# A change to a kernel

A Trainium2 kernel in Tile. Each change is traced through the code before it is run; then its result is given, and at the end why.

## The inputs

From the reference program:

~~~python
D_MODEL = 1024
BATCH = 1
SEQ = 512
DEPTH = 1
CTX_LEN = 256
GRID_W = 64
ROPE_BASE = 10000.0
NORM_EPS = 1e-6
DA_HEADS = 4
DA_QK_DIM = 64
DA_V_DIM = 2 * DA_QK_DIM
DA_WIDTH = DA_HEADS * DA_V_DIM
Q_BLOCK = 128
GLA_HEADS = 4
GLA_K_DIM = 64
GLA_V_DIM = 128
GLA_WIDTH = GLA_HEADS * GLA_V_DIM
GLA_GATE_RANK = 16
GLA_GATE_TAU = 16.0
GLA_CHUNK = 64
MIX_WIDTH = DA_WIDTH + GLA_WIDTH
IN_PROJ_SIZES = (DA_HEADS * 2 * DA_QK_DIM, DA_HEADS * 2 * DA_QK_DIM, DA_WIDTH,
                 GLA_HEADS * GLA_K_DIM, GLA_HEADS * GLA_K_DIM, GLA_WIDTH, GLA_WIDTH,
                 GLA_GATE_RANK, GLA_GATE_RANK)
IN_PROJ_DIM = sum(IN_PROJ_SIZES)
N_GROUPS = 4
EXPERTS_PER_GROUP = 8
N_EXPERTS = N_GROUPS * EXPERTS_PER_GROUP
TOP_K = 2
EXPERT_HIDDEN = 512
DISPATCH_BLOCK = 128
DEPTH_2 = 2
D_FF = 2816
FFN_RES_SCALE = 0.5
A_HEADS = 8
A_HEAD_DIM = 64
A_PATTERNS = ((128, 1), (512, 4), (2048, 16))
A_BLOCK = 128
B_HEADS = 4
B_HEAD_DIM = 128
B_CONV = 4
B_CHUNK = 64
C_GROUPS = 4
def setup_inputs(seed=0):
    out = dict(first_inputs(seed))
    for name, value in second_inputs(seed + 1).items():
        if name != "x":
            out[name + "_2"] = value
    return out
def setup_inputs(seed=0):
    import zlib
    import numpy as np
    out = dict(_drawn_inputs(seed))
    spreads = {}
    factors = {'norm_mix_g': 3.892,
     'da_lambda': 6.947,
     'da_subln_g': 36.155,
     'gla_gate_b': 3.247,
     'gla_norm_g': 8.0,
     'router_group_b': 44.168,
     'router_expert_b': 29.824,
     'odd_conv_b_2': 3.826,
     'odd_d_skip_2': 9.578,
     'norm_ffn_g': 8.0}
    for name, (base, spread) in spreads.items():
        noise = np.random.default_rng([zlib.crc32(name.encode()), seed]).standard_normal(out[name].shape)
        drawn = base * np.exp(spread * noise) if base else spread * noise
        out[name] = jnp.asarray(drawn.astype(out[name].dtype))
    for name, factor in factors.items():
        out[name] = (out[name] * factor).astype(out[name].dtype)
    return out
~~~

## The kernel

This version passes the check below. Parts that the changes do not touch are left out, as marked.

~~~python
from contextlib import ExitStack
import concourse.bass as bass
import concourse.tile as tile
from concourse import mybir
F32 = mybir.dt.float32
F32R = mybir.dt.float32r
I32 = mybir.dt.int32
AF = mybir.ActivationFunctionType
OP = mybir.AluOpType
AX = mybir.AxisListType
PSUM = bass.MemoryType.PSUM
EPS = 1e-6
D = 1024
KD = D // 128
# ... lines 15 to 17 left out
def const_array():
# ... lines 19 to 21 left out
    same = (p // 64) == (f // 64)
    parts = {"ident": p == f, "ones": np.ones((128, 128)), "bones": same, "bup": same & (p <= f),
             "blo": same & (p >= f), "up": p <= f, "sup": p < f}
    parts["iota8"] = np.arange(8)[None, :] - 8.0 + 0 * p
    parts["iota32"] = np.arange(32)[None, :] + 0.0 * p
    parts["slotcol"] = np.arange(16)[None, :] * 128.0 + p + 1
    parts["iota256"] = np.arange(256)[None, :] + 1.0 + 0 * p
    parts["neg"] = np.where(p > f, -1e30, 0.0)
    for s in range(6):
        b = 1 << s
        parts[f"lev{s}"] = (p // (2 * b) == f // (2 * b)) & (p // b % 2 == 0) & (f // b % 2 == 1)
    d = p + 384 - np.arange(512)[None, :]
    c = ((d >= 0) & (d <= 128)).astype(np.float64) + ((d >= 0) & (d % 4 == 0)) + ((d >= 0) & (d % 16 == 0))
    parts["lnc"] = 8 * np.where(c > 0, np.log(np.maximum(c, 1)), -1e30)
    arrs, n = [], 0
    for k, v in parts.items():
# ... lines 38 to 42 left out
    live = [[0, n, g] for g, n in streams]
# ... lines 44 to 56 left out
class Env:
# ... lines 58 to 63 left out
        at = (self.nc.sbuf_base + 31) // 32 * 32
# ... lines 65 to 77 left out
        self.held = {}
        self.low = heap
        self.zone = 16
        self.tmp = ctx.enter_context(tc.tile_pool(name="tmp", bufs=3))
        self.ps = ctx.enter_context(tc.tile_pool(name="ps", bufs=1, space=PSUM))
# ... lines 83 to 114 left out
    def g(self, name, dt=F32, n=1, brief=False):
# ... lines 116 to 119 left out
        for i in range(lo, hi - n + 1):
            if all(i + k in self.free_at for k in range(n)):
# ... lines 122 to 125 left out
                if best is None or age < best[0]:
                    best = (age, i)
        if best is None and brief and lo:
            return self.g(name, dt, n)
        assert best is not None, (name, n, sorted(self.free_at), [(v[1], v[3]) for v in self.held.values()])
# ... lines 131 to 135 left out
        self.held[id(ap)] = (ap, i, n, name)
        return ap
    def free(self, *aps):
        self.clock += 1
        for ap in aps:
            _, i, n, _ = self.held.pop(id(ap))
            for k in range(n):
                self.free_at[i + k] = self.clock
    def small(self, shape, name, dt=F32, bufs=2):
        return self.tmp.tile(shape, dt, name=name, bufs=bufs)
# ... lines 146 to 174 left out
    def bank(self, which="mm"):
        s = self.sets[which]
        s.append(s.pop(0))
        return self.ps.tile([128, 512], F32, tag=f"b{s[-1]}", name="bank", bufs=1)
    def aux(self):
        return self.bank("aux")
# ... lines 181 to 186 left out
    def lend(self, n, after=0):
# ... lines 188 to 193 left out
    def used_w(self, *views):
        for v in views:
            for i, (w, ap) in enumerate(self.lent):
                if w is v:
# ... lines 198 to 200 left out
    def load_w(self, src, kt, w, ring=None):
# ... lines 202 to 211 left out
        if ap is not None:
# ... lines 213 to 234 left out
        at.raw, at.split = v, split
# ... lines 236 to 298 left out
    def sum_squares(self, src, junk, parts=1):
        nc = self.nc
        ss = self.small([128, parts], "n_ss", bufs=4)
        w = src.shape[1] // parts
        for c in range(parts):
# ... lines 304 to 313 left out
    def norm_rows(self, src, gain=None, ss=None, xn=None):
        nc = self.nc
        if ss is None:
# ... lines 317 to 319 left out
        if gain is None:
# ... lines 321 to 380 left out
    at = E.load_split(w[:, c0:c0 + 256], KD, 256)
    for m in range(2):
        bank = E.bank()
# ... lines 384 to 387 left out
    at = E.load_split(w[:, c0:c0 + 128], KD, 128)
    bank = E.bank()
# ... lines 390 to 392 left out
    at = E.load_split(w[:, c0:c0 + 256], KD, 256, pw=256)
    for i in range(NT // 2):
        bank = E.bank()
# ... lines 396 to 400 left out
def conv4(E, bank, col, bias=0.0):
    nc = E.nc
    cv, th = E.g("cv"), E.g("th")
    nc.scalar.activation(cv, bank, AF.Identity, scale=col(3), bias=bias)
# ... lines 405 to 411 left out
    E.nc.scalar.activation(out, x, AF.Tanh, scale=0.5)
    E.nc.vector.scalar_tensor_tensor(out, out, 1.0, x, op0=OP.add, op1=OP.mult)
# ... lines 414 to 420 left out
def proj_32(E, bank, at, xh, xl):
    for k in range(KD):
        for x in (xh, xl):
            E.nc.tensor.matmul(bank[:64], at(k), x[:, k, :], start=k == 0 and x is xh, stop=k == KD - 1 and x is xl)
def proj_halves(E, jobs, xh, xl):
    for a, b in ((0, 256), (256, 512)):
        (at, banks), rest = jobs[0], jobs[1:]
        proj_32(E, banks[0][:, a:b], at, xh[:, :, a:b], xl[:, :, a:b])
        for at, banks in rest:
# ... lines 430 to 432 left out
class Ffn:
    def __init__(self, E, wg, wu, wd):
        self.E, self.wg, self.wu, self.wd = E, wg, wu, wd
# ... lines 436 to 439 left out
    def product(self, pg, pu, acts, view):
        E, nc = self.E, self.E.nc
        s = E.g("f_silu")
        nc.scalar.activation(s, pg, AF.Silu)
        nc.vector.tensor_tensor(s, s, pu, op=OP.mult)
# ... lines 445 to 447 left out
    def start(self, xh, xl):
        E = self.E
        acts = [[E.g("ah", F32R, 2), E.g("al", F32R, 2)] for m in range(2)]
        ws = [self.first, None]
        for a, b in ((0, 256), (256, 512)):
            banks = [[E.bank() if a == 0 else E.aux() for w in range(2)] for m in range(2)]
            for cc in range(2):
                if ws[cc] is None:
# ... lines 456 to 466 left out
        E, nc = self.E, self.E.nc
# ... lines 468 to 521 left out
class Even:
    def __init__(self, E, a):
        self.E, self.w, self.wout = E, a["even_w_in"], a["even_w_out"]
        self.a = a
    def preload(self):
        E = self.E
        self.first = [E.load_32(self.w[:, 3592 - 128:3592], pool=True), E.load_split(self.w[:, 2048:2304], KD, 256, pool=True)]
    def scalars(self, bank):
        E, nc, a = self.E, self.E.nc, self.a
# ... lines 531 to 565 left out
    def qkv(self, j, names, out):
        for nm in names:
            i0 = {"q": 0, "k": 4, "v": 8}[nm] + 2 * j
            yield from proj_T(self.E, self.w, 1536 + i0 * 128, self.xh, self.xl,
                              lambda m, bank: self.conv(nm, j, m, bank, out))
    def conv(self, nm, j, m, bank, out):
        cw = self.a["even_conv_cols"]
        i = {"q": 0, "k": 4, "v": 8}[nm] + 2 * j + m
        out[nm, m] = conv4(self.E, bank, lambda k: cw[:, k * 12 + i:k * 12 + i + 1])
    def start(self):
        E = self.E
# ... lines 577 to 587 left out
        E, nc = self.E, self.E.nc
# ... lines 589 to 597 left out
    def prep(self, h, q, k, v):
        E, nc = self.E, self.E.nc
        st = {}
        aux = lambda: E.bank(f"B{h % 2}")
# ... lines 602 to 609 left out
        pg = aux()
        for t in range(NT):
            nc.tensor.matmul(blk(pg, t), self.g[:, t, h:h + 1].to_broadcast([128, 128]), E.c("bup"),
                             start=True, stop=True)
        dt, qd = E.g("dt"), E.g("qd")
        for t in range(NT):
            nc.vector.tensor_scalar(blk(dt, t), blk(pg, t), self.gc[:, t, h:h + 1], 0.0, op0=OP.subtract, op1=OP.min)
        nc.scalar.activation(qd, pg, AF.Exp)
# ... lines 618 to 692 left out
        pu, pw = aux(), aux()
        for t in range(NT):
            nc.tensor.matmul(blk(pu, t), blk(y, t), blk(vb, t), start=True, stop=True)
# ... lines 696 to 698 left out
        nc.scalar.copy(vb, pu)
# ... lines 700 to 704 left out
        E, nc = self.E, self.E.nc
# ... lines 706 to 749 left out
        E, nc = self.E, self.E.nc
# ... lines 751 to 758 left out
    def finish(self, j):
        E, nc = self.E, self.E.nc
        sts, o, zg = self.pair(j), self.od, self.zg
# ... lines 762 to 792 left out
        E, nc = self.E, self.E.nc
# ... lines 794 to 805 left out
        E, nc = self.E, self.E.nc
# ... lines 807 to 851 left out
    def run(self, x, y, done, preload, before_out):
        E = self.E
# ... lines 854 to 857 left out
        E.nc.gpsimd.tensor_scalar(self.hw, self.hw, 0.5, None, op0=OP.mult)
        out = self.start()
        E.banks(mm=(0, 1), S=(0, 1), T=(2, 3, 4), B=(5, 6, 7), B0=(2, 3, 4), B1=(5, 6, 7))
# ... lines 861 to 864 left out
        nxt = {}
        weave((self.scan(self.pair(0)), 8), (chain(self.qkv(1, "kvq", nxt), self.gate(0)), 8))
        weave((self.finish(0), 2), (prep(2, nxt), 12), (prep(3, nxt), 12), (chain(self.gate(1), self.attn_proj(1)), 8))
        E.free(*x)
        weave((self.scan(self.pair(1)), 8), (self.attention(0), 24))
        E.banks(mm=(6, 7), S=(0, 1), T=(2, 3, 4), B=(5,))
        weave((self.attention(1), 18), (self.finish(1), 3), (out_part(E, self.wout, self.o, y, (0, 4)), 4))
        E.free(rare)
        E.banks(mm=range(0, 4), aux=range(4, 8))
        before_out()
        drain(out_part(E, self.wout, self.o, y, (2, 6), preload, done))
    def pair(self, j):
        return self.st[2 * j], self.st[2 * j + 1]
def out_part(E, w, o, y, first, preload=None, done=None):
# ... lines 879 to 904 left out
class Odd:
    def __init__(self, E, a):
        self.E, self.a, self.w = E, a, a["odd_w_in"]
    def preload(self):
        E = self.E
# ... lines 910 to 912 left out
        E = self.E
# ... lines 914 to 921 left out
        E, nc, a = self.E, self.E.nc, self.a
# ... lines 923 to 979 left out
    def group_BC(self, g, bT=None, cT=None):
        E, nc = self.E, self.E.nc
        if bT is None:
# ... lines 983 to 998 left out
    def quad_in(self, q, banks=None):
        E, nc = self.E, self.E.nc
        cw, cb = self.a["odd_conv_cols"], self.a["odd_conv_bias"]
        x = [E.g("x") for i in range(2)]
        xv = [t.rearrange("p (a c) -> p a c", a=2) for t in x]
        def evac(m, bank):
# ... lines 1005 to 1009 left out
            for i2 in range(2):
                nc.scalar.copy(xv[i2][:, :, m * 128:(m + 1) * 128],
                               p[:, i2 * 256:i2 * 256 + 256].rearrange("p (a c) -> p a c", a=2))
            E.free(cv)
        if banks is None:
# ... lines 1015 to 1026 left out
        E, nc = self.E, self.E.nc
# ... lines 1028 to 1110 left out
    def group_out(self, g, y, acc, done, preload=None):
        E, nc = self.E, self.E.nc
# ... lines 1113 to 1132 left out
        nxt = normed(0)
        for t in range(NT):
            oh, ol = nxt
            if t < NT - 1:
                nxt = normed(t + 1)
# ... lines 1138 to 1152 left out
    def run(self, x, acc, done, preload, before_out):
        E = self.E
        self.xh, self.xl = (t.rearrange("p (k t) -> p k t", k=KD) for t in x)
        self.start()
        E.banks(mm=(0, 1), aux=(2, 3), Q=(4, 5, 6, 7))
# ... lines 1158 to 1165 left out
        for g in range(4):
# ... lines 1167 to 1170 left out
            nxt = [E.g("yo") for t in range(NT)]
            weave((self.quad(2 * g + 1, y), 10), (ahead(g + 1), 6))
            prev, y = y, nxt
        weave((self.quad(7, y), 10), (self.group_out(2, prev, acc, done), 4))
        E.free(self.ac, self.idr, self.scal_ap)
        E.banks(mm=range(0, 4), aux=range(4, 8))
# ... lines 1177 to 1190 left out
class Mixer1:
    def __init__(self, E, a):
        self.E, self.a, self.w = E, a, a["w_in"]
    def mod_start(self):
        E, nc, a = self.E, self.E.nc, self.a
# ... lines 1196 to 1209 left out
        E, nc = self.E, self.E.nc
        bank = E.bank("M")
# ... lines 1212 to 1231 left out
        E, nc = self.E, self.E.nc
# ... lines 1233 to 1246 left out
        self.E.nc.sync.dma_start(t, bass.AP(tensor=d.tensor, offset=d.offset, ap=[[0, 128], [1, 1024]]))
        return t
    def inputs_start(self):
        E, nc, a = self.E, self.E.nc, self.a
# ... lines 1251 to 1272 left out
        E, nc = self.E, self.E.nc
# ... lines 1274 to 1284 left out
    def proj_T(self, c0, ncol, lat, ctx, at=None):
        E = self.E
        at = at or E.load_split(self.w[:, c0:c0 + ncol], KD, ncol)
        for m in range(ncol // 128):
            ms = (m * 128, m * 128 + 128)
            if lat is not None:
# ... lines 1291 to 1294 left out
            if ctx is not None:
# ... lines 1296 to 1300 left out
        E = self.E
        at = E.load_split(self.w[:, c0:c0 + 256], KD, 256, pw=256)
# ... lines 1303 to 1313 left out
        E = self.E
# ... lines 1315 to 1320 left out
        E, nc, a = self.E, self.E.nc, self.a
# ... lines 1322 to 1331 left out
        at = E.load_32(self.w[:, 3104 - 128:3104])
# ... lines 1333 to 1346 left out
        E, nc = self.E, self.E.nc
# ... lines 1348 to 1356 left out
        E, nc = self.E, self.E.nc
# ... lines 1358 to 1382 left out
    def gla_chain(self, d, ft, o):
        E, nc = self.E, self.E.nc
        tri = E.c("bup" if d == 0 else "blo")
        gs = self.gates[d]
        aux = lambda: E.bank(f"g{ft}")
# ... lines 1388 to 1391 left out
        for part, n, t0 in ((0, LC, 0), (1, NT, LC)):
# ... lines 1393 to 1397 left out
            banks.append((p, n * 128, part))
# ... lines 1399 to 1401 left out
        for p, w, part in banks:
            nch = w // 64
            c0 = 0 if part == 0 else 4
# ... lines 1405 to 1411 left out
            src = self.kc[:, ft * L:(ft + 1) * L] if part == 0 else self.kl[ft]
            nc.gpsimd.tensor_tensor(ke[:, :w], ke[:, :w], src, op=OP.mult)
            if part == 1:
# ... lines 1415 to 1422 left out
            o0 = 0 if part == 0 else L
# ... lines 1424 to 1438 left out
    def gla_states(self, d, ft, kt, ebl, qd, sc, o, aux):
        E, nc = self.E, self.E.nc
        order = list(range(12)) if d == 0 else [3, 2, 1, 0] + list(range(11, 3, -1))
        hs = [E.g("hist", brief=True) for i in range(2)]
        at = lambda c: blk(hs[c // 4], c % 4)
# ... lines 1444 to 1446 left out
        for i in range(0, 11, 4):
# ... lines 1448 to 1457 left out
            for i2 in steps:
                c, nxt = order[i2], order[i2 + 1]
                Sn = at(nxt - 4) if nxt >= 4 else blk(gst, i2 % 3)
# ... lines 1461 to 1484 left out
        E = self.E
# ... lines 1486 to 1494 left out
        E, nc = self.E, self.E.nc
# ... lines 1496 to 1517 left out
        E, nc = self.E, self.E.nc
# ... lines 1519 to 1523 left out
        E, nc, a = self.E, self.E.nc, self.a
# ... lines 1525 to 1547 left out
        E, nc = self.E, self.E.nc
# ... lines 1549 to 1557 left out
        E, nc = self.E, self.E.nc
# ... lines 1559 to 1572 left out
    def da_start(self):
        E, nc = self.E, self.E.nc
        zero = E.g("zero")
        nc.gpsimd.memset(zero, 0.0)
        self.qm = [[E.g("qm", F32R) for part in range(2)] for m in range(2)]
# ... lines 1578 to 1583 left out
        E = self.E
# ... lines 1585 to 1589 left out
        E, nc = self.E, self.E.nc
# ... lines 1591 to 1658 left out
    def out_part(self, ops, part, gt, h):
        E, nc = self.E, self.E.nc
        w = self.a["w_out"]
        r0 = part * 512
        ch = [E.load_split(w[r0 + k * 128:r0 + (k + 2) * 128, :], 2, D, pw=512) for k in range(0, 4, 2)]
        for t in range(NT):
            tt = slice(t * 128, (t + 1) * 128)
            if part == 0:
                h.append(E.g("h", n=2))
                nc.sync.dma_start(h[t], self.a["x"][0][tt, :])
            for c in range(2):
# ... lines 1670 to 1675 left out
                (nc.vector if part and t == NT - 1 else nc.gpsimd).tensor_tensor(h[t][:, cs], h[t][:, cs], y, op=OP.add)
# ... lines 1677 to 1681 left out
        E, nc, a = self.E, self.E.nc, self.a
        E.banks(mm=range(0, 4), aux=range(4, 7), M=(7,))
# ... lines 1684 to 1697 left out
        E.banks(mm=(0, 1), S=(2, 3, 4), T=(5, 6), aux=(5, 6), M=(7,))
# ... lines 1699 to 1703 left out
        E.banks(mm=(6, 7), aux=(0, 1, 2, 3, 4, 5))
        weave((self.gla_gates(), 7), (self.gla_q(), 2))
        E.borrow(3, 0)
        E.banks(mm=(6, 7), aux=(6, 7), g0=(0, 1, 2), g1=(3, 4, 5))
# ... lines 1708 to 1716 left out
        E.banks(mm=range(0, 4), aux=range(4, 8))
# ... lines 1718 to 1730 left out
CAP = 64
class Moe:
    ONCE = 4
    def __init__(self, E, a):
        self.E, self.a = E, a
    def bcast_rows(self, name, cols):
        E, nc = self.E, self.E.nc
# ... lines 1738 to 1744 left out
        E, nc = self.E, self.E.nc
# ... lines 1746 to 1753 left out
        E, nc, a = self.E, self.E.nc, self.a
# ... lines 1755 to 1775 left out
        E, nc = self.E, self.E.nc
# ... lines 1777 to 1779 left out
        self.tmp, self.cut = E.carve("rtmp", 4)
# ... lines 1781 to 1803 left out
    def route(self, lg):
        E, nc = self.E, self.E.nc
        io4, io8, io32 = E.c("iota8")[:, 0:4], E.c("iota8"), E.c("iota32")
        sm = lambda name, n=None: self.cut([128, NT] if n is None else [128, NT, n])
# ... lines 1808 to 1827 left out
        nc.vector.tensor_reduce(m2, es, axis=AX.X, op=OP.max)
        self.first_hot(o2, es, m2, 8, io8, "8")
        w0, w1 = kp(), kp()
        nc.vector.tensor_tensor(m2, m2, m1, op=OP.subtract)
        nc.scalar.activation(m2, m2, AF.Exp)
        nc.vector.tensor_scalar(w0, m2, 1.0, None, op0=OP.add)
        nc.vector.reciprocal(w0, w0)
        nc.vector.tensor_tensor(w0, w0, gs, op=OP.mult)
        nc.vector.tensor_tensor(w1, w0, m2, op=OP.mult)
        self.ws = (w0, w1)
        sh = [128, 2 * NT, 32]
        ee = self.cut(sh)
        for i, o in enumerate((o1, o2)):
            nc.vector.tensor_tensor(ee[:, i * NT:(i + 1) * NT, :].rearrange("p t (g e) -> p t g e", g=4),
                                    og.unsqueeze(3).to_broadcast([128, NT, 4, 8]),
                                    o.unsqueeze(2).to_broadcast([128, NT, 4, 8]), op=OP.mult)
        et, run = self.cut([128, NT, 32]), self.cut([128, NT + 1, 32])
        nc.gpsimd.memset(run[:, 0, :], 0.0)
        nc.vector.tensor_tensor(et, ee[:, 0:NT, :], ee[:, NT:2 * NT, :], op=OP.add)
        for t in range(NT):
            nc.vector.tensor_tensor(run[:, t + 1, :], run[:, t, :], et[:, t, :], op=OP.add)
        flat = lambda v: v.rearrange("p t e -> p (t e)")
        p = E.aux()
        nc.tensor.matmul(p[:, 0:128], E.c("sup"), flat(et), start=True, stop=False)
        nc.tensor.matmul(p[:, 0:128], E.ones, flat(run[:, 0:NT, :]), start=False, stop=True)
        p2 = E.aux()
        nc.tensor.matmul(p2[:, 0:32], E.ones, run[:, NT, :], start=True, stop=True)
        e, r = self.cut([128, 2 * NT]), self.cut([128, 2 * NT])
        prod = [self.cut(sh) for i in range(2)]
        nc.vector.tensor_tensor(prod[0], ee, io32.unsqueeze(1).to_broadcast(sh), op=OP.mult)
        nc.vector.tensor_reduce(e, prod[0], axis=AX.X, op=OP.add)
        nc.vector.tensor_scalar(e, e, float(CAP), 1.0, op0=OP.mult, op1=OP.add)
        nc.vector.tensor_tensor(prod[1].rearrange("p (i t) e -> p i (t e)", i=2), ee.rearrange("p (i t) e -> p i (t e)", i=2),
                                p[:, 0:128].unsqueeze(1).to_broadcast([128, 2, 128]), op=OP.mult)
        nc.vector.tensor_reduce(r, prod[1], axis=AX.X, op=OP.add)
        self.slots = self.keep([128, 2 * NT])
        nc.vector.tensor_tensor(e, e, r, op=OP.add)
        nc.vector.scalar_tensor_tensor(self.slots, r, float(CAP), e, op0=OP.is_lt, op1=OP.mult)
        self.after = (ee, r, p2, prod[0])
    def rest(self):
        E, nc = self.E, self.E.nc
        ee, r, p, prod = self.after
        cnt = self.cut([128, 32])
        nc.vector.tensor_copy(cnt, p[:, 0:32])
        ext = self.cut([128, 32])
        nc.vector.tensor_scalar(ext, cnt, float(CAP), None, op0=OP.is_gt)
        for m in range(2, T // CAP):
            nc.vector.scalar_tensor_tensor(ext, cnt, float(m * CAP), ext, op0=OP.is_gt, op1=OP.add)
        p2 = E.aux()
        nc.tensor.transpose(p2[:32, 0:128], ext, E.ident)
        extT = self.cut([32, 128])
        nc.vector.tensor_copy(extT, p2[:32, 0:128])
        p3 = E.aux()
        nc.tensor.matmul(p3[:, 0:32], extT, E.c("sup")[:32, 0:32], start=True, stop=True)
        nc.tensor.matmul(p3[:, 32:64], extT, E.c("up")[:32, 0:32], start=True, stop=True)
        before = self.cut([128, 32])
        self.upto = self.keep([128, 32])
        nc.vector.tensor_copy(before, p3[:, 0:32])
        nc.vector.tensor_copy(self.upto, p3[:, 32:64])
        self.ovs = self.keep([128, 2 * NT])
        b = self.cut([128, 2 * NT])
        nc.vector.tensor_tensor(prod, ee, before.unsqueeze(1).to_broadcast([128, 2 * NT, 32]), op=OP.mult)
        nc.vector.tensor_reduce(b, prod, axis=AX.X, op=OP.add)
        nc.vector.tensor_scalar(b, b, float(CAP), 1.0 - CAP, op0=OP.mult, op1=OP.add)
        nc.vector.tensor_tensor(b, b, r, op=OP.add)
        nc.vector.scalar_tensor_tensor(self.ovs, r, float(CAP), b, op0=OP.is_ge, op1=OP.mult)
        self.srow = [self.bcast_rows(f"srow{i}", self.slots[:, i * NT:(i + 1) * NT]) for i in range(2)]
        self.wrow = [self.bcast_rows(f"wrow{i}", self.ws[i]) for i in range(2)]
        E.free(self.tmp)
    def hots(self, slots, offset, width):
        E, nc = self.E, self.E.nc
        iota = E.c("iota256")[:, 0:width]
        hots = E.g("hot", F32R, max(1, NT * width // 512))
        sc = slots
        if not isinstance(offset, int) or offset:
            sc = E.small([128, 2 * NT], "hsc", bufs=4)
            nc.vector.tensor_scalar(sc, slots, float(offset) if isinstance(offset, int) else offset, None, op0=OP.subtract)
        for t in range(NT):
            f, oh = E.g("hotf"), hots[:, t * width:(t + 1) * width]
            nc.vector.tensor_scalar(f[:, :width], iota, sc[:, t:t + 1], None, op0=OP.is_equal)
# ... lines 1908 to 1927 stand in the diff
        j, c = E.g("cj"), E.g("comb", F32R)
        ws = E.small([128, 2], "ws", bufs=4)
        for i in range(2):
            nc.vector.scalar_tensor_tensor(j, srow[i], col, self.wrow[i], op0=OP.is_equal, op1=OP.mult,
                                           accum_out=ws[:, i:i + 1])
        nc.vector.tensor_scalar(j, srow[0], col, None, op0=OP.is_equal)
        nc.vector.scalar_tensor_tensor(c, srow[1], col, j, op0=OP.is_equal, op1=OP.add)
# ... lines 1935 to 1946 stand in the diff
                    for e in range(2):
                        nc.tensor.matmul(bank[half(e), :], xv[:, k, s0 + e * 64:s0 + e * 64 + 64], ws[e][:, kk, :],
                                         start=k == 0, stop=k == KD - 1)
                E.used_w(*ws)
        s = E.g("es")
        nc.scalar.activation(s, pg, AF.Silu)
        nc.vector.tensor_tensor(s, s, pu, op=OP.mult)
        pt = E.aux()
        for k in range(4):
            E.transpose(blk(pt, k), blk(s, k))
        E.free(s)
        hT = E.g("ehT")
        nc.scalar.copy(hT, pt)
        then()
        c, wcol = self.scatter_hot(self.srow, self.slotcol[:, e0 // 2:e0 // 2 + 1])
        po = [E.bank(), E.bank()]
        for q in range(2):
            ws = [E.load_w(a["expert_w_down"][e0 + e][q * 256:(q + 1) * 256, :], 2, 1024)[0] for e in range(2)]
            for kk in range(2):
                k = 2 * q + kk
                for n in range(2):
                    for e in range(2):
                        nc.tensor.matmul(po[n][half(e), :], hT[:, k * 128 + e * 64:k * 128 + e * 64 + 64],
                                         ws[e][:, kk, n * 512:(n + 1) * 512], start=k == 0, stop=k == 3)
            E.used_w(*ws)
        E.free(hT)
        return c, self.weighted(po, wcol)
    def weighted(self, po, wcol):
        E, nc = self.E, self.E.nc
        out = []
        for n in range(2):
            f, hi, lo = E.g("yf"), E.g("yh", F32R), E.g("yl", F32R)
            nc.vector.scalar_tensor_tensor(f, po[n], wcol, self.gate[:, n * 512:n * 512 + 512], op0=OP.mult, op1=OP.mult)
            nc.scalar.copy(hi, f)
            nc.vector.tensor_tensor(lo, f, hi.bitcast(F32), op=OP.subtract)
            E.free(f)
            out.append((hi, lo))
        return out
    def combine(self, parts, h, t):
        E, nc = self.E, self.E.nc
        for n in range(2):
            p = E.bank()
            for i, (c, ys) in enumerate(parts):
                for j, y in enumerate(ys[n]):
                    nc.tensor.matmul(p, blk(c, t), y, start=i == 0 and j == 0, stop=i == len(parts) - 1 and j == 1)
            hh = h[t][:, n * 512:n * 512 + 512]
            nc.vector.tensor_tensor(hh, hh, p, op=OP.add)
        if t == NT - 1:
            for c, ys in parts:
                E.free(c, *ys[0], *ys[1])
    def overflow(self, h):
        E, nc, a = self.E, self.E.nc, self.a
        orow = [self.bcast_rows(f"orow{i}", self.ovs[:, i * NT:(i + 1) * NT]) for i in range(2)]
        j = E.const.tile([128, 1], F32, name="ovj")
        off = E.const.tile([128, 1], F32, name="ovoff")
        col = E.const.tile([128, 1], F32, name="ovcol")
        le = E.const.tile([128, 32], F32, name="ovle")
        ef = E.const.tile([128, 1], F32, name="ovef")
        ints = E.const.tile([128, 2], I32, name="ovint")
        nc.vector.memset(j, 0.0)
        ring = E.ring[:3]
        nc.vector.tensor_copy(ints[:, 0:1], self.upto[:, 31:32])
        n = nc.values_load(ints[0:1, 0:1], min_val=0, max_val=2 * T // CAP)
        with self.E.tc.For_i(0, n, 1):
            nc.vector.tensor_scalar(off, j, float(CAP), None, op0=OP.mult)
            nc.vector.tensor_tensor(col, off, self.slotcol[:, 0:1], op=OP.add)
            nc.vector.tensor_scalar(le, self.upto, j, None, op0=OP.is_le)
            nc.vector.tensor_reduce(ef, le, axis=AX.X, op=OP.add)
            nc.vector.tensor_copy(ints[:, 1:2], ef)
            e = nc.values_load(ints[0:1, 1:2], engines=[mybir.EngineType.SP], min_val=0, max_val=NE - 1)
            xe, xv = self.gather(self.hots(self.ovs, off, CAP), CAP)
            pg, pu = E.bank(), E.bank()
            for nm, bank in (("expert_w_gate", pg), ("expert_w_up", pu)):
                for q in range(2):
                    w = E.load_w(a[nm][bass.ds(e, 1), q * 512:(q + 1) * 512, :].rearrange("a k f -> (a k) f"), 4, 512, ring)[0]
                    for kk in range(4):
                        k = 4 * q + kk
                        nc.tensor.matmul(bank[:CAP, :], xv[:, k, :CAP], w[:, kk, :], start=k == 0, stop=k == KD - 1)
            E.free(xe)
            s = E.g("es")
            nc.scalar.activation(s[:CAP], pg[:CAP], AF.Silu)
            nc.vector.tensor_tensor(s[:CAP], s[:CAP], pu[:CAP], op=OP.mult)
            pt = E.aux()
            for k in range(4):
                nc.tensor.transpose(pt[:, k * 64:k * 64 + 64], blk(s, k)[:CAP, :], E.ident[:CAP, :CAP])
            E.free(s)
            hT = E.g("ehT")
            nc.scalar.copy(hT[:, 0:256], pt[:, 0:256])
            c, wcol = self.scatter_hot(orow, col)
            po = [E.bank(), E.bank()]
            for q in range(2):
                w = E.load_w(a["expert_w_down"][bass.ds(e, 1), q * 256:(q + 1) * 256, :].rearrange("a k f -> (a k) f"),
                             2, 1024, ring)[0]
                for kk in range(2):
                    k = 2 * q + kk
                    for m in range(2):
                        nc.tensor.matmul(po[m][:CAP, :], hT[:, k * 64:k * 64 + 64], w[:, kk, m * 512:(m + 1) * 512],
                                         start=k == 0, stop=k == 3)
            E.free(hT)
            ys = []
            for m in range(2):
                y = E.g("oy")
                nc.vector.scalar_tensor_tensor(y[:CAP], po[m][:CAP], wcol[:CAP], self.gate[:CAP, m * 512:m * 512 + 512],
                                               op0=OP.mult, op1=OP.mult)
                ys.append(y)
            for t in range(NT):
                for m in range(2):
                    p = E.bank()
                    nc.tensor.matmul(p, blk(c.bitcast(F32), t)[:CAP], ys[m][:CAP], start=True, stop=True)
                    hh = h[t][:, m * 512:m * 512 + 512]
                    nc.vector.tensor_tensor(hh, hh, p, op=OP.add)
            E.free(c, *ys)
            nc.vector.tensor_scalar(j, j, 1.0, None, op0=OP.add)
        E.free(*orow)
    def run(self, h, gate, gains, preload, done):
        E, nc = self.E, self.E.nc
        self.gate = gate
        self.slotcol = E.c("slotcol")
        E.zone = 24
# ... lines 2066 to 2077 stand in the diff
                gains()
            parts.append(self.pair(g * 4 + 2, xv, 128))
            E.free(xe)
            if g == 7:
                E.less_raw()
                E.zone = 16
                self.overflow(h)
                E.free(self.keep_, *self.srow, *self.wrow, gate, *self.xh, *self.xl)
                preload()
            for t in range(NT):
                self.combine(parts, h, t)
                if g == 7:
                    done(t)
NAMES = ["x", "c", "ctx", "c_ctx", "w_ada", "b_ada", "norm_mix_g", "norm_ffn_g", "w_in", "da_lambda", "da_subln_g",
         "gla_gate_w2", "gla_gate_b", "gla_norm_g", "w_out", "router_group_w", "router_group_b", "router_expert_w",
         "router_expert_b", "expert_w_gate", "expert_w_up", "expert_w_down", "final_norm_g", "norm_w_2",
         "ffn_w_gate_2", "ffn_w_up_2", "ffn_w_down_2", "even_w_in_2", "even_conv_w_2", "even_a_log_2",
         "even_dt_bias_2", "even_head_norm_w_2", "even_w_out_2", "odd_w_in_2", "odd_conv_w_2", "odd_conv_b_2",
         "odd_dt_bias_2", "odd_a_log_2", "odd_d_skip_2", "odd_out_norm_w_2", "odd_w_out_2"]
FIRST = {"w_ada", "w_in", "w_out", "gla_gate_w2", "gla_gate_b", "da_lambda", "router_group_w", "router_expert_w",
         "expert_w_gate", "expert_w_up", "expert_w_down", "even_w_in_2", "even_conv_w_2", "even_w_out_2", "odd_w_in_2",
         "odd_conv_w_2", "odd_w_out_2"}
HEAP = 68
def body(tc, args, out):
    a = {}
    for n, ap in args.items():
        a[n[:-2] if n.endswith("_2") else n] = ap[0] if n in FIRST else ap
    with ExitStack() as ctx:
        E = Env(ctx, tc, a["cst"], 5, 8, HEAP)
        nc = E.nc
        m1, moe = Mixer1(E, a), Moe(E, a)
        h = m1.run(moe)
        a["even_conv_cols"] = E.cols("ecw", a["even_conv_w"].rearrange("k (i p) -> (k i) p", p=128))
        a["odd_conv_cols"] = E.cols("ocw", a["odd_conv_w"].rearrange("k (i p) -> (k i) p", p=128))
        a["odd_conv_bias"] = E.cols("ocb", a["odd_conv_b"].rearrange("a (i p) -> (a i) p", p=128))
        fw = lambda l, i: Ffn(E, a["ffn_w_gate"][l, i], a["ffn_w_up"][l, i], a["ffn_w_down"][l, i])
        ffns = [[fw(l, i) for i in range(2)] for l in range(2)]
        even, odd = Even(E, a), Odd(E, a)
        for name in ("even_conv_cols", "odd_conv_cols", "odd_conv_bias"):
            nc.gpsimd.tensor_scalar(a[name], a[name], 0.5, None, op0=OP.mult)
        nw = a["norm_w"]
        st = {}
        def gains():
            st["g"] = g1, g12, sq1 = [E.gain_row(a["final_norm_g"]), E.gain_row(nw[0, 0]), E.g("gain", n=2)]
            nc.gpsimd.tensor_tensor(g12, g12, g1, op=OP.mult)
            nc.gpsimd.tensor_tensor(sq1, g1, g1, op=OP.mult)
        def ahead():
            ffns[0][0].preload(True)
            st["x"] = E.new_x()
        def done(t):
            E.norm_twice(h[t], t, *st["g"], *st["x"])
            if t < 2:
                ffns[0][0].first[t].split()
        moe.run(h, m1.gt2, gains, ahead, done)
        E.free(*st["g"])
        x = st["x"]
        def sub(part, gi, scale, nxt, ahead, **kw):
            y = {}
            st = {}
            def done(t):
                if t == 0:
                    st["g"] = E.gain_row(nw[gi[0], gi[1]])
                    if nxt is not None:
                        st["n"] = E.gain_row(nw[nxt[0], nxt[1]])
                        st["x"] = E.new_x()
                r = E.add_norm(h[t], [y[t, 0], y[t, 1]], st["g"], scale, t == NT - 1, nxt is not None)
                if nxt is not None:
                    E.norm_to_T(h[t], t, st["n"], *st["x"], *r)
                else:
                    nc.sync.dma_start(out[0, t * 128:(t + 1) * 128, :], h[t])
            part.run(x, y, done, ahead, **kw)
            E.free(st["g"])
            if nxt is not None:
                E.free(st["n"])
            return st.get("x")
        x = sub(ffns[0][0], (0, 1), 0.5, (0, 2), even.preload)
        E.spill(h)
        x = sub(even, (0, 3), 1.0, (0, 4), ffns[0][1].preload, before_out=lambda: E.unspill(h))
        x = sub(ffns[0][1], (0, 5), 0.5, (1, 0), ffns[1][0].preload)
        x = sub(ffns[1][0], (1, 1), 0.5, (1, 2), odd.preload)
# ... lines 2158 to 2176 left out
~~~

## The check

Each version is built for the chip and then run in the instruction-level simulator with its race detector on. The run must end, and the outputs must be finite and agree with the reference within bounds. A version can fail by a data race, a semaphore race, a deadlock, NaN or inf, wrong values, a read of memory that it has not written, or a refusal by the build. The simulator fills memory that was never written with NaN and refuses most reads of bytes that still belong to an earlier tile. Tile gives a tile its slot at its first write; tiles of one tag take their slots in the order in which the code first writes them, while other ready work may be reordered; a deadlock over slots is found when the kernel is built. The race detector takes semaphore waits and drains, with what follows from them, as order. Queue order serves between TensorE's matmuls and transposes, except in the row-tile case below; on another engine it does not order a compute instruction's write after an earlier compute instruction's read, whatever the distance. It also counts as data races, when nothing orders them, two engines on one PSUM bank and 32-partition quadrant, reads included; two matmuls from different row tiles of one tiling mode into one bank and quadrant; and two Pool instructions in which different Q7 cores both read or both write the same 16 partitions, the cores being counted from each operand's start partition. A wait on an engine's compute instruction covers its earlier compute instructions. Most reads of SBUF or PSUM bytes last written under another tensor's name are refused, padding included.

## Change 1, to the kernel above

~~~diff
--- before.py
+++ after.py
@@ -1908,20 +1908,21 @@
             nc.vector.scalar_tensor_tensor(oh, iota, sc[:, NT + t:NT + t + 1], f[:, :width], op0=OP.is_equal, op1=OP.add)
             E.free(f)
         return hots
-    def gather(self, hots, width, xe=None):
+    def gather(self, hots, width, xe=None, part=None):
         E, nc = self.E, self.E.nc
         ohs = [hots[:, t * width:(t + 1) * width] for t in range(NT)]
         xe = xe if xe is not None else E.g("xe", n=KD * width // 512)
         xv = xe.rearrange("p (k s) -> p k s", k=KD)
-        for k in range(KD):
-            p = E.bank()
+        for k in range(KD) if part is None else range(4 * part, 4 * part + 4):
+            p = E.aux() if part else E.bank()
             ks = slice(k * 128, (k + 1) * 128)
             for t in range(NT):
                 nc.tensor.matmul(p[:, :width], self.xh[t][:, ks], ohs[t], start=t == 0, stop=False)
                 nc.tensor.matmul(p[:, :width], self.xl[t][:, ks], ohs[t], start=False, stop=t == NT - 1)
             nc.scalar.activation(xv[:, k, :width], p[:, :width], AF.Identity, scale=self.A[:, k:k + 1],
                                  bias=self.B[:, k:k + 1])
-        E.free(hots)
+        if part != 0:
+            E.free(hots)
         return xe, xv
     def scatter_hot(self, srow, col):
         E, nc = self.E, self.E.nc
@@ -1935,12 +1936,14 @@
         nc.vector.tensor_tensor(ws[:, 0:1], ws[:, 0:1], ws[:, 1:2], op=OP.add)
         E.free(j)
         return c, ws[:, 0:1]
-    def pair(self, e0, xv, s0, then=lambda: None):
+    def pair(self, e0, xv, s0, half1=lambda: None, then=lambda: None):
         E, nc, a = self.E, self.E.nc, self.a
         half = lambda e: slice(e * 64, e * 64 + 64)
         pg, pu = E.bank(), E.bank()
-        for nm, bank in (("expert_w_gate", pg), ("expert_w_up", pu)):
-            for q in range(2):
+        for q in range(2):
+            if q:
+                half1()
+            for nm, bank in (("expert_w_gate", pg), ("expert_w_up", pu)):
                 ws = [E.load_w(a[nm][e0 + e][q * 512:(q + 1) * 512, :], 4, 512)[0] for e in range(2)]
                 for kk in range(4):
                     k = 4 * q + kk
@@ -2066,12 +2069,14 @@
         E.more_raw(self.ONCE)
         xe = E.g("xe", n=4)
         self.route(self.lg)
-        nxt = self.gather(self.hots(self.slots, 0, 256), 256, xe)
+        hot0 = self.hots(self.slots, 0, 256)
+        nxt = self.gather(hot0, 256, xe, 0)
         for g in range(8):
             xe, xv = nxt
             if g < 7:
                 hots = self.hots(self.slots, (g + 1) * 256, 256)
-            parts = [self.pair(g * 4, xv, 0, self.rest if g == 0 else lambda: None)]
+            parts = [self.pair(0, xv, 0, lambda: self.gather(hot0, 256, xe, 1), self.rest) if g == 0 else
+                     self.pair(g * 4, xv, 0)]
             if g < 7:
                 nxt = self.gather(hots, 256)
             else:
~~~

### Trace

1. Hunks in order.
   - `gather` gains `part`. With `part=None` it keeps k = 0..7. With 0 it does k = 0..3 in `E.bank()`. With 1 it does k = 4..7 in `E.aux()`. `hots` is freed unless `part` is 0.
   - `pair` gains `half1`, placed before `then`. Its loops are swapped: q is outer, gate/up is inner, and `half1()` runs before q = 1.
   - `run` keeps `hot0`, gathers part 0 up front and passes part 1 plus `self.rest` to the first pair.
   - Touched: heap buffer `xe` (n=4), `hot0` (two blocks), PSUM tags of sets mm and aux, and the weight ring.

2. Does every reader of `xv` find its data? The part 0 activations write `xv[:, 0..3, :256]`. In `pair(0, ...)`, q = 0 has k = 4*0+kk = 0..3, so gate and then up read only written columns. At q = 1, `half1()` issues k = 4..7 before the gate matmuls with k = 4..7. The second pair, `self.pair(g * 4 + 2, xv, 128)`, comes later and reads all eight. The views come from the same `xe` object, so the name is unchanged. Each write is traced before its read, so the RAW edges exist.

3. Are the arguments bound rightly? For g = 0 the call is `self.pair(0, xv, 0, lambda..., self.rest)`, giving half1 = gather and then = rest. The lambda runs inside that call, when `xe` is still nxt's first buffer. For g = 1..7 both are defaults. `self.rest` still runs exactly once, after the transposes. The returned value of `half1` is dropped, and part 1 changed the same buffer.

4. Does accumulation survive the swap? pg gets k = 0,1,2,3, then pu 0..3, then gate 4..7, then up 4..7. `start=k == 0` fires once per bank and half, and `stop` fires at k = 7. pg and pu are different banks. The halves are partitions 0-63 and 64-127, hence quadrants 0-1 and 2-3. The Trainium skill's PSUM page says `first_mm` clears one bank over the quadrants written, so e = 1's start leaves e = 0's bits alone. K is 128 throughout, so no row tiles are mixed.

5. Do the part 1 banks hit pg or pu? The last printed call before this code sets mm = 0..3 and aux = 4..7 (lines 1718-1730 are left out). Part 0 rotates all four mm banks, then pg and pu take the next two. Part 1 takes aux only, so the open sums are not claimed. Each gather bank has its own start at t = 0 and stop at t = 3, and is read by one activation. Tile orders TensorE and ScalarE on it.

6. Who else lives in aux? `route` takes `p` and then `p2 = E.aux()`, and keeps `p2` in `self.after`. `rest` later reads it with `nc.vector.tensor_copy(cnt, p[:, 0:32])`. Let p2 be bank 5. Part 1 takes 6, 7, 4, 5, so k = 7 wants p2's bank under the same tag with bufs=1, while p2's reader is coded later, in `then()`. In the old code only `pt` (bank 6) came between. This is the serious suspicion: overwritten data, or a slot cycle.

7. Overwrite: the k = 7 tile gets its slot at its first write, after p2's release, and that release depends on all of p2's accessors, the later-coded copy included. So counts are not clobbered.

8. Cycle: does the `cnt` copy depend, directly or through others, on the k = 7 matmul? Its input is p2, written by the `E.ones` matmul over `run[:, NT, :]` in `route`. Its output `cnt` is a fresh `self.cut` of the `rtmp` carve; the carve's body is left out, but successive cuts hold simultaneously live values, so they must be distinct. It reads nothing of `xe`, `hT`, pg or `pt`. The copy is therefore ready as soon as route's matmul has ended, and ready work may be placed ahead of the stalled TensorE matmul. Nothing in VectorE order is fixed before scheduling. The bank-5 wait is met by the copy, so no cycle closes. No loop or critical section stands between them: `For_i` is only in `overflow`, at g = 7.

9. Following aux uses: `pt` takes bank 6, whose earlier tile is k = 4 and is released by its activation. In `rest`, p2' takes 7 and p3 takes 4, whose earlier tiles are k = 5 and k = 6, again released by activations. None of those activations needs a later tile. `bcast_rows` is partly unseen, but it follows the copy in code and needs only completed tiles.

10. Heap lifetime. `hot0` is now held while `hots(self.slots, 256, 256)` is built: two further blocks at that point, plus one `hotf`. The `rtmp` carve is held then, but `srow`, `wrow` and every `parts` block are not. Steady iterations hold current `xe` 4, next `xe` 4, `hots` 2, `srow`/`wrow` 4 and five blocks of parts. The new point holds `xe` 4, hots 4, `hotf` 1 and rtmp 4, and beside them the blocks that `E.more_raw(self.ONCE)` has lent. Placement by age may shift, and contiguity for the next n = 4 `xe` cannot be computed with the body of `g` partly left out.

11. Is `hot0` freed once and not too early? Part 0 skips the free; part 1 frees it after tracing its last matmuls. `E.free` pops `id(ap)`, and the same object is passed. Later reuse, such as `es`, is traced after those reads, so the WAR edge applies. For g ≥ 1, `part != 0` with None is true, so `hots` is freed as before.

12. Weight ring: each inner trip loads two pieces, uses them and calls `E.used_w(*ws)`. The total is still eight pieces, in order g0, u0, g1, u1. No lent piece stays in use over `half1`, which loads no weights. The address `[q * 512:(q + 1) * 512]` still matches k = 4q + kk.

13. Weighing: the data coverage, the accumulation flags and the frees close. The riskiest new access is k = 7's write to p2's bank before `rest` in code order. It closes because `nc.vector.tensor_copy(cnt, p[:, 0:32])` has no dependency on the gather and can be issued first. If it fails, a build-time slot deadlock is the likeliest cause, with heap contiguity second. The forecast is a pass, with that reservation.

Verdict before the run: it passes the check (chance of passing: 71 in 100).

### Result

The version passed the check.

## Why change 1 passed

A near version deadlocked:

~~~text
DeadlockException: Deadlock detected!
Tile hsc_6245 (needed by I-6246, InstTensorScalarPtr from kernel.py::1904) is waiting for a slot of tag 'hsc' (without tag= or offset=, a tile's tag is its name) of pool 'tmp' (bufs=4); all of that tag's slots are held by hsc_4725, hsc_5105, hsc_5485, hsc_5865.
Tile bank_4320 (needed by I-4321, InstMatmult from kernel.py::1920) is waiting for a slot of tag 'b0' of pool 'ps' (bufs=1); all of that tag's slots are held by bank_4270.
Tile bank_4330 (needed by I-4331, InstMatmult from kernel.py::1920) is waiting for a slot of tag 'b1' of pool 'ps' (bufs=1); all of that tag's slots are held by bank_4271.
[cut]
~~~

From that version to this one:

~~~diff
--- before.py
+++ after.py
@@ -1915,5 +1915,5 @@
         xv = xe.rearrange("p (k s) -> p k s", k=KD)
         for k in range(KD) if part is None else range(4 * part, 4 * part + 4):
-            p = E.bank()
+            p = E.aux() if part else E.bank()
             ks = slice(k * 128, (k + 1) * 128)
             for t in range(NT):
~~~

The weak place is the second half of the gather, which now runs while `pg` and `pu` hold open sums. `half1()` comes before q = 1, and the q = 1 matmuls read `xv[:, k, ...]` for k = 4..7. The line that keeps this right is `p = E.aux() if part else E.bank()`.

With `p = E.bank()`, the mm set of four rotates as follows: part 0 takes 0, 1, 2, 3; `pg` takes 0, `pu` takes 1; part 1 takes 2, 3, 0, 1. So k = 6 needs `pg`'s slot and k = 7 needs `pu`'s. Those are released only after their readers, which need the q = 1 matmuls, which need the columns of k = 6 and 7. That is a cycle.

The near version's message fits: two gather matmuls wait for `b0` and `b1`, held by the adjacent tiles bank_4270 and bank_4271. That these are `pg` and `pu` is likely; the message does not name them. The `hsc` wait is likely downstream, as later `hots` calls pile up behind the stall.

From aux, part 1 takes 6, 7, 4, 5 if `route`'s `p` and `p2` are 4 and 5. `p2`'s late reader, the `cnt` copy, needs nothing from the gather. The rule comes from the code (`bufs=1`, `bank()`'s rotation) and the message.

On a chip. No chip run of this version is shown, and a pass in the simulator leaves that open.

The trace in hindsight. The forecast was right. Step 5 decided it: part 1 takes aux only, so the open sums in `pg` and `pu` are not claimed. It did not follow what the mm set would have done, and step 13 ranked `p2`'s bank as the riskiest access, although the near version stuck on `b0` and `b1`. The recounts hold: in aux, k = 7 on `p2`'s bank, then `pt` on that of k = 4; eight weight pieces; two blocks for `hot0`.

Step 8 rested on the unprinted carve, step 9 on the partly unseen `bcast_rows`, and step 10 on the unprinted part of `g`. The pass settles the slot-cycle doubt and the heap-contiguity doubt for this build.

To carry over. When a producer is moved between the matmuls of an open PSUM accumulation that reads its result, run the bank rotation by hand and check that none of the producer's tiles, in a `bufs=1` tag, lands on the open sums' banks. Check as well that any tile already waiting in the set it uses instead has a reader independent of that producer.
